# A change to a kernel

A Trainium2 kernel in raw Bass. Each change is traced through the code before it is run; then its result is given, and at the end why.

## The inputs

From the reference program:

~~~python
D_MODEL = 1024
BATCH = 1
SEQ = 1024
DEPTH = 1
CHUNK = 64
D_MIX = D_MODEL
SWA_HEADS = 8
SWA_KV_HEADS = 2
SWA_HEAD_DIM = 64
SWA_GROUP = SWA_HEADS // SWA_KV_HEADS
SWA_WIDTH = SWA_HEADS * SWA_HEAD_DIM
SWA_KV_WIDTH = SWA_KV_HEADS * SWA_HEAD_DIM
WINDOW = 128
WINDOW_CHUNKS = WINDOW // CHUNK
GLA_HEADS = 4
GLA_KEY_DIM = 64
GLA_VAL_DIM = 128
GLA_K_WIDTH = GLA_HEADS * GLA_KEY_DIM
GLA_V_WIDTH = GLA_HEADS * GLA_VAL_DIM
GLA_GATE_RANK = 16
GLA_TAU = 16.0
N_EXPERTS = 32
TOP_K = 4
D_FF_EXPERT = D_MODEL
SWIGLU_LIMIT = 7.0
SWIGLU_ALPHA = 1.702
EXPERT_BLOCK = 128
EPS = 1e-6
IN_SPLITS = (SWA_WIDTH, SWA_KV_WIDTH, SWA_KV_WIDTH, GLA_K_WIDTH, GLA_K_WIDTH, GLA_V_WIDTH, GLA_GATE_RANK, GLA_V_WIDTH)
D_IN_PROJ = sum(IN_SPLITS)
kernel_name = "hymba_gla_swa_sink_moe_adaln_block"
_drawn_inputs = setup_inputs
def setup_inputs(seed: int = 0) -> dict:
    key = jax.random.key(seed)
    ks = jax.random.split(key, 24)
    L, D, E, F = DEPTH, D_MODEL, N_EXPERTS, D_FF_EXPERT
    def nrm(k, shape, scale):
        return jax.random.normal(k, shape, jnp.float32) * scale
    return {
        "x": nrm(ks[0], (BATCH, SEQ, D), 1.0),
        "c": nrm(ks[1], (BATCH, D), 1.0),
        "norm1_g": 1.0 + nrm(ks[2], (L, D), 0.05),
        "w_ada": nrm(ks[3], (L, D, 6 * D), 0.5 * D ** -0.5),
        "b_ada": nrm(ks[4], (L, 6 * D), 0.02),
        "w_in": nrm(ks[5], (L, D, D_IN_PROJ), D ** -0.5),
        "q_norm_g": 1.0 + nrm(ks[6], (L, SWA_HEAD_DIM), 0.05),
        "k_norm_g": 1.0 + nrm(ks[7], (L, SWA_HEAD_DIM), 0.05),
        "sinks": nrm(ks[8], (L, SWA_HEADS), 0.5),
        "w_gla_gate2": nrm(ks[9], (L, GLA_GATE_RANK, GLA_K_WIDTH), GLA_GATE_RANK ** -0.5),
        "b_gla_gate": nrm(ks[10], (L, GLA_K_WIDTH), 0.1),
        "gla_norm_g": 1.0 + nrm(ks[11], (L, GLA_VAL_DIM), 0.05),
        "w_out": nrm(ks[12], (L, D_MIX, D), D_MIX ** -0.5),
        "norm2_g": 1.0 + nrm(ks[13], (L, D), 0.05),
        "w_router": nrm(ks[14], (L, D, E), D ** -0.5),
        "b_router": nrm(ks[15], (L, E), 0.01),
        "w_gate": nrm(ks[16], (L, E, D, F), D ** -0.5),
        "b_gate": nrm(ks[17], (L, E, F), 0.02),
        "w_up": nrm(ks[18], (L, E, D, F), D ** -0.5),
        "b_up": nrm(ks[19], (L, E, F), 0.02),
        "w_down": nrm(ks[20], (L, E, F, D), F ** -0.5),
        "b_down": nrm(ks[21], (L, E, D), 0.02),
    }
def setup_inputs(seed=0):
    import zlib
    import numpy as np
    out = dict(_drawn_inputs(seed))
    spreads = {}
    factors = {'norm1_g': 2.822,
     'q_norm_g': 7.469,
     'k_norm_g': 8.0,
     'sinks': 8.0,
     'b_gla_gate': 4.481,
     'gla_norm_g': 3.776,
     'b_router': 24.985,
     'b_gate': 34.066,
     'b_up': 47.561,
     'b_down': 34.093,
     'norm2_g': 3.872}
    for name, (base, spread) in spreads.items():
        noise = np.random.default_rng([zlib.crc32(name.encode()), seed]).standard_normal(out[name].shape)
        drawn = base * np.exp(spread * noise) if base else spread * noise
        out[name] = __import__('jax').numpy.asarray(drawn.astype(out[name].dtype))
    for name, factor in factors.items():
        out[name] = (out[name] * factor).astype(out[name].dtype)
    return out
~~~

## The kernel

This version passes the check below. Parts that the changes do not touch are left out, as marked.

~~~python
import math
from contextlib import ExitStack
import numpy as np
import concourse.bass as bass
from concourse import mybir
F32 = mybir.dt.float32
F32R = mybir.dt.float32r
I32 = mybir.dt.int32
U32 = mybir.dt.uint32
ALU = mybir.AluOpType
ACT = mybir.ActivationFunctionType
AX_X = mybir.AxisListType.X
P = 128
D = 1024
T = 1024
KT = D // P
NT = T // P
CH = 64
# ... lines 19 to 32 left out
NE, TOPK = 32, 4
LIMIT, ALPHA = 7.0, 1.702
NEG = -1.0e30
CAP = 192
CAP2 = CAP - P
MAXJ = (T - 1) // CAP
MAXOV = (T * TOPK) // CAP
MAIN = NE * CAP
SLOTS = (NE + MAXOV) * CAP
TABLE = SLOTS + CAP
# ... lines 43 to 45 left out
NRAW, NHL = 6, 4
LEAD = 3
assert 8 + LEAD == NCH - 1
POOL_CHUNKS = (1, 4, 7, 10)
ACOLS = 512
NA = 6 * D // ACOLS
EARLY = 5
# ... lines 53 to 60 stand in the diff
def constants():
    u = np.arange(P)[:, None]
    t = np.arange(P)[None, :]
    same = lambda b: (u // b) == (t // b)
    mid = BASE * (t // BASE) + BASE // 2 - 1
    base_q = ((u > mid) & (u <= t)).astype(np.float32) - ((u > t) & (u <= mid)).astype(np.float32)
    e = [base_q, (same(CH) & (u <= t)).astype(np.float32)]
# ... lines 68 to 70 left out
    e += [-base_q, (same(CH) & (u > t)).astype(np.float32)]
# ... lines 72 to 75 left out
    a = np.arange(CH)[:, None]
    j = np.arange(2 * CH)[None, :]
    dist = np.abs(CH + a - j).astype(np.float32)
    alibi = (-slopes[:, None, None] * dist).reshape(QH // 2, P, P).transpose(1, 0, 2)
    parts = {
        "ident": np.eye(P, dtype=np.float32),
        "ones": np.ones((P, P), np.float32),
        "before": (u < t).astype(np.float32),
# ... lines 84 to 87 left out
        "slot0": np.tile(np.arange(NE, dtype=np.float32) * CAP, (P, 1)),
        "over": np.tile(np.repeat(np.arange(MAXOV, dtype=np.float32), NE), (P, 1)),
        "token": (np.arange(NT)[None, :] * P + np.arange(P)[:, None]).astype(np.float32),
# ... lines 91 to 104 left out
class Steps:
    def __init__(self, eng, sem, tile, count):
        self.eng, self.sem, self.base, self.count, self.n = eng, sem, tile * count, count, 0
    def __call__(self, instruction, then_wait=True):
        instruction.then_inc(self.sem, 1)
        self.n += 1
        if then_wait:
            self.eng.wait_ge(self.sem, self.base + self.n)
    def end(self):
        assert self.n == self.count, (self.n, self.count)
def build(nc, a, out):
    ctx = ExitStack()
    with ctx:
        def sem(name):
            return ctx.enter_context(nc.semaphore(name))
        def sb(stack, name, shape, dt=F32):
            return stack.enter_context(nc.sbuf_tensor(name, shape, dt))
# ... lines 122 to 124 left out
        slot_dram = nc.dram_tensor("slot_dram", [TABLE, 1], I32, kind="Internal").ap()
        rows_dram = nc.dram_tensor("rows_dram", [SLOTS, D], F32, kind="Internal").ap()
        tr0, tr1, pj0, pj1, pj2, sa, s_b, gb = [
            ctx.enter_context(nc.psum_tensor(n, [P, 512], F32))
            for n in ("tr0", "tr1", "pj0", "pj1", "pj2", "sa", "s_b", "gb")]
        const = sb(ctx, "const", [P, CONST.shape[1]])
        late = sb(ctx, "late", [P, 8, ACOLS])
        onehot = sb(ctx, "onehot", [P, NT, TOPK, NE])
        weights = sb(ctx, "weights", [P, NT, TOPK])
        slot_all = sb(ctx, "slot_all", [P, NT * TOPK], I32)
        slot_main = sb(ctx, "slot_main", [P, NT * TOPK], I32)
        slot_over = sb(ctx, "slot_over", [P, NT * TOPK], I32)
        w_main = sb(ctx, "w_main", [P, NT * TOPK])
# ... lines 138 to 143 stand in the diff
            at, n = CONST_AT[name]
            return const[0:rows, at:at + n]
        ident = cst("ident")
        mix = ExitStack()
        sh1 = sb(mix, "sh1", [P, D])
        gs1 = sb(mix, "gs1", [P, D])
        g1, sh2, gs2, g2 = [late[:, 2 * i:2 * i + 2, :].rearrange("p a n -> p (a n)") for i in range(4)]
        c_act = sb(mix, "c_act", [P, KT])
# ... lines 152 to 170 left out
        qT = sb(early, "qT", [HD, 2, QH, CH])
        kTw = sb(early, "kTw", [HD, KVH, CH + P])
# ... lines 173 to 207 left out
        w_o = sb(mix, "w_o", [P, KT, D])
        y_in = [sb(mix, f"y_in{i}", [P, KT, P]) for i in range(2)]
        x_res = [sb(mix, f"x_res{i}", [P, D]) for i in range(2)]
        h2 = [sb(mix, f"h2_{i}", [P, D]) for i in range(2)]
        h2T = sb(mix, "h2T", [P, KT, P])
        w_r = sb(mix, "w_r", [P, KT, NE])
        n2_wide = sb(mix, "n2_wide", [P, D])
        br_wide = sb(mix, "br_wide", [P, NE])
        ss2 = sb(mix, "ss2", [P, 2])
        lg = sb(mix, "lg", [P, NE])
        top = sb(mix, "top", [P, 8])
        topi = sb(mix, "topi", [P, 8], U32)
        topf = sb(mix, "topf", [P, 4])
        tope = sb(mix, "tope", [P, 4])
        tops = sb(mix, "tops", [P, 2])
        zero_i = sb(mix, "zero_i", [P, TABLE // P], I32)
        chosen = sb(mix, "chosen", [P, NT, NE])
        prior = sb(mix, "prior", [P, NT + 1, NE])
        slotmap = sb(mix, "slotmap", [P, NT, NE])
        far = sb(mix, "far", [P, NT, NE])
        count = sb(mix, "count", [P, NE])
        more = sb(mix, "more", [P, MAXJ, NE])
        incl = sb(mix, "incl", [P, NE])
# ... lines 231 to 236 stand in the diff
        part_d = ExitStack()
        b_cols = sb(part_d, "b_cols", [P, 3, KT, NE])
        b_now = sb(part_d, "b_now", [P, 3, KT])
        slot_ids = sb(part_d, "slot_ids", [P, 2], I32)
        x_got = sb(part_d, "x_got", [P, 2, D])
        xT = sb(part_d, "xT", [P, KT, 2, CAP], F32R)
        g_sb = sb(part_d, "g_sb", [P, 2, CAP])
        u_sb = sb(part_d, "u_sb", [P, 2, CAP])
        sg_sb = sb(part_d, "sg_sb", [P, 2, CAP])
        av_sb = sb(part_d, "av_sb", [P, 2, CAP])
        actT = sb(part_d, "actT", [P, KT, 2, CAP], F32R)
        yT2 = sb(part_d, "yT2", [P, 4, 2, CAP])
# ... lines 249 to 254 left out
        raw = [sb(part_d, f"raw{i}", [P, KT, WCOLS]) for i in range(NRAW)]
        part_d.close()
        part_e = ExitStack()
        rows = [sb(part_e, f"rows{i}", [P, D]) for i in range(NROWS)]
# ... lines 259 to 292 left out
        wo_filled, x1_steps, x1_ready = sem("wo_filled"), sem("x1_steps"), sem("x1_ready")
        ss2_ready, r2_steps, r2_ready = sem("ss2_ready"), sem("r2_steps"), sem("r2_ready")
        h2_steps, h2_ready = sem("h2_steps"), sem("h2_ready")
        c_stored = [sem(f"c_stored{i}") for i in range(2)]
        h2t_filled, h2t_lo, h2t_hi, lg_filled = sem("h2t_filled"), sem("h2t_lo"), sem("h2t_hi"), sem("lg_filled")
# ... lines 298 to 304 stand in the diff
        hi_ready, lo_dve, lo_pool = sem("hi_ready"), sem("lo_dve"), sem("lo_pool")
        ids_loaded, x_gathered = sem("ids_loaded"), sem("x_gathered")
        xt_filled, xt_hi, xt_lo = sem("xt_filled"), sem("xt_hi"), sem("xt_lo")
        b_now_ready = sem("b_now_ready")
# ... lines 309 to 313 left out
        row_loaded = [sem(f"row_loaded{i}") for i in range(NROWS)]
# ... lines 315 to 318 left out
        block = ctx.enter_context(nc.Block())
        def apart(eng):
            eng.sem_inc(passed, 1)
        @block.sync
        def _(sp):
# ... lines 324 to 327 left out
            for i in range(EARLY):
# ... lines 329 to 333 left out
                if i == 1:
                    sp.dma_start(n1_wide[:], a["norm1_g"].broadcast_to([P, D])).then_inc(norms_loaded, 16)
# ... lines 336 to 340 left out
            sp.dma_start(bg_wide[:], a["b_gla_gate"].broadcast_to([P, GKW])).then_inc(small_loaded, 16)
            sp.dma_start(gn_wide[:], a["gla_norm_g"].broadcast_to([P, GV])).then_inc(small_loaded, 16)
            for half in range(2):
# ... lines 344 to 348 left out
                for chunk in range(2):
                    sp.dma_start(sink[lo:hi, 4 * chunk:4 * chunk + 4],
                                 a["sinks"].rearrange("a (j two) -> a two j", two=2)[:, half, :].broadcast_to([CH, 4]),
                                 allow_slow_non_contiguous=True).then_inc(small_loaded, 16)
            def load_x(n):
                sp.wait_ge(h_steps, n * 6 - 2)
                sp.dma_start(x_in[:], a["x"][0, bass.ds(n * P, P), :]).then_inc(x_loaded, 16)
            def store_y(m):
# ... lines 357 to 359 left out
                sp.dma_start(y_dram[bass.ds(m, 1)].rearrange("a p n -> (a p) n"),
                             yT[:].rearrange("p k t -> p (k t)")).then_inc(y_stored, 16)
            def load_late(j):
                wait(sp, mod_filled, EARLY + j if not isinstance(j, int) or j else 0)
                sp.dma_start(ada_late[:], w_ada[:, :, bass.ds(j * ACOLS + EARLY * ACOLS, ACOLS)]).then_inc(ada_loaded[0], 16)
                sp.dma_start(b_row_late[:], a["b_ada"][:, bass.ds(j * ACOLS + EARLY * ACOLS, ACOLS)]).then_inc(ada_loaded[0], 16)
# ... lines 366 to 368 left out
            with sp.Fori(0, NT - 3) as m:
# ... lines 370 to 378 left out
            sp.dma_start(br_wide[:], a["b_router"].broadcast_to([P, NE])).then_inc(rt_loaded, 16)
            sp.dma_start(n2_wide[:], a["norm2_g"].broadcast_to([P, D])).then_inc(rt_loaded, 16)
            def load_c(t, s):
                sp.dma_start(y_in[s][:].rearrange("p k t -> p (k t)"),
                             y_dram[bass.ds(t, 1)].rearrange("a p n -> (a p) n")).then_inc(yx_loaded[s], 16)
                sp.dma_start(x_res[s][:], a["x"][0, bass.ds(t * P, P), :]).then_inc(yx_loaded[s], 16)
# ... lines 385 to 390 left out
            last_b = [(la_ready, NT), (y_ready, NT), (s0_ready, NT)]
            def load_w(e, b, ci):
                which, c = chunk_of(ci)
                s = ci % NRAW
                g = b * NCH + ci - NRAW + 1
                if not (isinstance(g, int) and g <= 0):
                    wait_split(sp, b, ci - NRAW, g)
                src = w_of[which]
                src = src[bass.ds(e, 1)].rearrange("a (k p) n -> p (a k) n", p=P)
                sp.dma_start(raw[s][:], src[:, :, c * WCOLS:(c + 1) * WCOLS]).then_inc(raw_loaded[s], 16)
            def wait_split(eng, b, ci, g):
                eng.wait_ge(hi_ready, g)
                apart(eng)
                bb, cc = (b, ci) if ci >= 0 else (b - 1, ci + NCH)
                on_pool = sum(1 for x in range(cc + 1) if x in POOL_CHUNKS)
                pool_count = bb * len(POOL_CHUNKS) + on_pool
                dve_count = bb * (NCH - len(POOL_CHUNKS)) + (cc + 1 - on_pool)
                if cc in POOL_CHUNKS:
# ... lines 409 to 419 stand in the diff
                sp.wait_ge(h2_ready, t + 1)
                sp.dma_start(h2_dram[bass.ds(t * P, P), :], h2[s][:]).then_inc(c_stored[s], 16)
            with sp.Fori(0, NT // 2 - 1) as i:
                for s in range(2):
# ... lines 424 to 429 stand in the diff
            for s in range(2):
                sp.wait_ge(c_stored[s], 16 * NT)
            for j, name in enumerate(("b_gate", "b_up", "b_down")):
                sp.dma_start(b_rows[:, j, :], a[name][0]).then_inc(bias_loaded, 16)
            for ci in range(NRAW, NCH):
                load_w(0, 0, ci)
            with sp.Fori(1, NE) as b:
                for ci in range(NCH):
                    load_w(b, b, ci)
            sp.wait_ge(slots_ready, 2)
            further = sp.value_load(blocks[0:1, 1:2], min_val=0, max_val=MAXOV)
            with sp.If(further > 0):
                total = sp.value_load(blocks[0:1, 0:1], min_val=NE + 1, max_val=NE + MAXOV)
                with sp.Fori(NE, total) as b:
                    e = sp.value_load(expert_of[0:1, bass.ds(b, 1)], min_val=0, max_val=NE - 1)
                    for ci in range(NCH):
                        load_w(e, b, ci)
            with sp.Else():
                sp.nop()
# ... lines 449 to 460 left out
            def after_experts():
                n_blocks = sp.value_load(blocks[0:1, 0:1], min_val=NE, max_val=NE + MAXOV)
# ... lines 463 to 465 left out
                apart(sp)
            after_experts()
            with sp.If(further > 0):
# ... lines 469 to 474 left out
            with sp.Else():
# ... lines 476 to 478 left out
            sp.nop()
        @block.gpsimd
        def _(pool):
            for s in range(3):
                pool.wait_ge(mod_taken[s], EARLY_TAKEN[s])
            def norm_in(n):
                st = Steps(pool, h_steps, n, 6)
                st.n = 1
                pool.wait_ge(h_steps, n * 6 + 1)
                apart(pool)
                st(nc.gpsimd.tensor_scalar(ssx[:, 0:1], ssx[:, 0:1], 1.0 / D, EPS, ALU.mult, ALU.add))
                st(nc.gpsimd.tensor_tensor(ssx[:, 1:2], ssx[:, 0:1], cst("minus_half"), ALU.pow))
                apart(pool)
                st(nc.gpsimd.tensor_scalar(h[:], x_in[:], ssx[:, 1:2], None, ALU.mult))
                st(nc.gpsimd.tensor_tensor(h[:], h[:], gs1[:], ALU.mult))
                st(nc.gpsimd.tensor_tensor(h[:], h[:], sh1[:], ALU.add))
                st.end()
            def rq_pow(n):
                st = Steps(pool, rq_steps, n, 1)
                pool.wait_ge(ss_ready, n * 2 + 2)
                apart(pool)
                st(nc.gpsimd.tensor_scalar(rq[:], ssq[:], 1.0 / HD, EPS, ALU.mult, ALU.add))
                nc.gpsimd.tensor_tensor(rq[:], rq[:], cst("minus_half").broadcast_to([P, QH + KVH]), ALU.pow).then_inc(rq_ready, 1)
                st.end()
            def ro_pow(m):
                st = Steps(pool, ro_steps, m, 1)
                pool.wait_ge(so_ready, m + 1)
                apart(pool)
                st(nc.gpsimd.tensor_scalar(ro[:], sso[:], 1.0 / GV, EPS, ALU.mult, ALU.add))
                nc.gpsimd.tensor_tensor(ro[:], ro[:], cst("minus_half").broadcast_to([P, GH]), ALU.pow).then_inc(ro_ready, 1)
# ... lines 509 to 512 left out
            with pool.Fori(0, NT - 2) as m:
# ... lines 514 to 519 left out
            def r2_pow(t):
                st = Steps(pool, r2_steps, t, 1)
                pool.wait_ge(ss2_ready, t + 1)
                apart(pool)
                st(nc.gpsimd.tensor_scalar(ss2[:, 0:1], ss2[:, 0:1], 1.0 / D, EPS, ALU.mult, ALU.add))
                nc.gpsimd.tensor_tensor(ss2[:, 1:2], ss2[:, 0:1], cst("minus_half"), ALU.pow).then_inc(r2_ready, 1)
                st.end()
# ... lines 527 to 541 stand in the diff
                wait(pool, x_gathered, b * 32)
                pool.dma_start(slot_ids[:, 0:1], slot_dram[bass.ds(b * CAP, P), :]).then_inc(ids_loaded, 16)
                pool.dma_start(slot_ids[0:CAP2, 1:2], slot_dram[bass.ds(b * CAP + P, CAP2), :]).then_inc(ids_loaded, 16)
            def gather(b):
                pool.wait_ge(ids_loaded, b * 32 + 32)
                wait(pool, xt_filled, b * 4)
                apart(pool)
                nc.gpsimd.indirect_dma_start(x_got[:, 0, :], None, h2_dram,
                                             bass.IndirectOffsetOnAxis(slot_ids[:, 0:1], 0)).then_inc(x_gathered, 16)
                nc.gpsimd.indirect_dma_start(x_got[0:CAP2, 1, :], None, h2_dram,
                                             bass.IndirectOffsetOnAxis(slot_ids[0:CAP2, 1:2], 0)).then_inc(x_gathered, 16)
            load_ids(0)
# ... lines 554 to 559 stand in the diff
                    pool.wait_ge(hi_ready, b * NCH + ci + 1)
                    nc.gpsimd.tensor_tensor(w_lo[ci % NHL][:], raw[ci % NRAW][:], w_hi[ci % NHL][:].bitcast(F32),
                                            ALU.subtract).then_inc(lo_pool, 1)
                    if i == 0:
                        gather(b + 1)
            further = pool.value_load(blocks[0:1, 1:2], min_val=0, max_val=MAXOV)
# ... lines 566 to 568 left out
            apart(pool)
            def fetch(table, source, first):
                for j in range(NT * TOPK):
                    n = first + j
                    if n >= NROWS:
                        pool.wait_ge(row_used, n - NROWS + 1)
                    nc.gpsimd.indirect_dma_start(rows[n % NROWS][:], None, source,
                                                 bass.IndirectOffsetOnAxis(table[:, j:j + 1], 0)
                                                 ).then_inc(row_loaded[n % NROWS], 16)
            with pool.If(further > 0):
                fetch(slot_over, rows_dram, 0)
                fetch(slot_main, rows_dram[0:MAIN, :], NT * TOPK)
            with pool.Else():
                fetch(slot_main, rows_dram[0:MAIN, :], 0)
            pool.nop()
        @block.scalar
        def _(act):
# ... lines 586 to 610 left out
            def take_q(n):
                act.wait_ge(qk_filled, n + 1)
                wait(act, sc_filled, n)
                nc.scalar.activation(qT[:, :, 0:QH:2, :].rearrange("p c h t -> p h c t"),
                                     tr0[0:HD, :].rearrange("p (h c t) -> p h c t", t=CH, c=2),
                                     ACT.Copy, scale=qk_g[0:HD, 0:1])
                act.wait_ge(k_moved, n + 1)
                nc.scalar.activation(kTw[:, 0, CH:], sa[0:HD, 0:P], ACT.Copy,
# ... lines 619 to 630 left out
            def softplus(n):
                st = Steps(act, zl_steps, n, 1)
# ... lines 633 to 648 left out
            def take_pv(m):
                act.wait_ge(pv_filled, m + 1)
                wait(act, y_stored, m * 16)
                v = sa[0:HD, :].rearrange("p (h q) -> p h q", q=CH)
                nc.scalar.copy(yT[0:HD, 0:4, 0:CH], v[:, 0:QH:2, :])
                nc.scalar.copy(yT[HD:P, 0:4, 0:CH], v[:, 1:QH:2, :]).then_inc(pv_a, 1)
# ... lines 655 to 660 left out
            def take_kg(m):
                act.wait_ge(kg_filled, m + 1)
                for chunk in range(2):
                    rows_of = slice(chunk * CH, (chunk + 1) * CH)
# ... lines 665 to 676 left out
            def take_late(m):
                act.wait_ge(mod_filled, m + EARLY)
                apart(act)
                nc.scalar.copy(late[:, bass.ds(m, 1), :].rearrange("p a n -> p (a n)"), gb[:]).then_inc(mod_taken[0], 1)
# ... lines 681 to 741 left out
            act.wait_ge(slots_ready, 2)
# ... lines 743 to 746 left out
            def high_part(b, ci):
                act.wait_ge(raw_loaded[ci % NRAW], (b * (NCH // NRAW) + ci // NRAW + 1) * 16)
# ... lines 749 to 752 left out
                nc.scalar.copy(w_hi[ci % NHL][:], raw[ci % NRAW][:]).then_inc(hi_ready, 1)
            def x_high(b, q):
                act.wait_ge(xt_filled, b * 4 + q + 1)
                bank = (tr0, tr1)[q % 2]
                nc.scalar.copy(xT[:, 2 * q:2 * q + 2, 0, :],
                               bank[:, 0:2 * CAP].rearrange("p (k t) -> p k t", t=CAP)).then_inc(xt_hi, 1)
# ... lines 759 to 818 left out
            def store_rows(b):
                act.wait_ge(y_taken, b * 2 + 2)
                act.dma_start(rows_dram[bass.ds(b * CAP, P), :], y_out[:, 0, :]).then_inc(rows_stored, 16)
                act.dma_start(rows_dram[bass.ds(b * CAP + P, CAP2), :], y_out[0:CAP2, 1, :]).then_inc(rows_stored, 16)
            further = act.value_load(blocks[0:1, 1:2], min_val=0, max_val=MAXOV)
            with act.If(further > 0):
                for s in range(2):
                    act.wait_ge(c_stored[s], 16 * NT)
                for at_row in range(MAIN, SLOTS, T):
                    n = min(T, SLOTS - at_row)
                    act.dma_start(rows_dram[at_row:at_row + n, :], h2_dram[0:n, :]).then_inc(tail_filled, 16)
                act.wait_ge(tail_filled, 16 * math.ceil((SLOTS - MAIN) / T))
# ... lines 831 to 833 left out
            act.wait_ge(table_cleared, 16)
# ... lines 835 to 852 left out
        def _(dve):
# ... lines 854 to 860 left out
                ins = nc.vector.tensor_scalar(c_wide[:, k, :], cst("ones"), c_act[:, k:k + 1], None, ALU.mult)
# ... lines 862 to 873 left out
            for i in (2, 3):
                half = slice((i - 2) * ACOLS, (i - 1) * ACOLS)
                dve.wait_ge(mod_filled, i + 1)
                nc.vector.scalar_tensor_tensor(gs1[:, half], (pj0, pj1, pj2)[i % 3][:], 1.0, n1_wide[:, half],
                                               ALU.add, ALU.mult).then_inc(mod_taken[i % 3], 1)
# ... lines 879 to 894 left out
            def heads_squared(n):
                dve.wait_ge(sq_squared, n + 1)
                wait(dve, rq_ready, n)
                nc.vector.tensor_reduce(ssq[:, 0:QH], sqs[:, 0:QW].rearrange("p (h d) -> p h d", d=HD),
                                        AX_X, ALU.add).then_inc(ss_ready, 1)
            def keys_squared(n):
                dve.wait_ge(skv_squared, n + 1)
                nc.vector.tensor_reduce(ssq[:, QH:], sqs[:, QW:].rearrange("p (h d) -> p h d", d=HD),
                                        AX_X, ALU.add).then_inc(ss_ready, 1)
# ... lines 904 to 921 left out
            def take_qk(n):
                wait(dve, sc_filled, n)
                nc.vector.tensor_copy(kTw[:, :, 0:CH], kTw[:, :, P:P + CH]).then_inc(k_moved, 1)
# ... lines 925 to 956 left out
            def softmax_max(m):
# ... lines 958 to 965 left out
                nc.vector.tensor_tensor(stat[:, 2, :], sink[:], stat[:, 1, :], ALU.add).then_inc(max_ready, 1)
# ... lines 967 to 976 left out
            def take_pT(m):
                dve.wait_ge(pt_filled, m + 1)
                wait(dve, pv_filled, m)
                nc.vector.tensor_copy(pT[:, 1, :], s_b[:]).then_inc(pt_b, 1)
            def take_pv(m):
                dve.wait_ge(pv_filled, m + 1)
                wait(dve, y_stored, m * 16)
                v = s_b[0:HD, :].rearrange("p (h q) -> p h q", q=CH)
                nc.vector.tensor_copy(yT[0:HD, 0:4, CH:P], v[:, 0:QH:2, :])
                nc.vector.tensor_copy(yT[HD:P, 0:4, CH:P], v[:, 1:QH:2, :]).then_inc(pv_b, 1)
            def decayed(m, c):
# ... lines 988 to 991 left out
                nc.vector.tensor_tensor(qf[:, c], fac[:, 0:5, :],
                                        gqk[:, c, :].unsqueeze(1).broadcast_to([P, 5, P]), ALU.mult)
                nc.vector.tensor_copy(dec[:, c, :], fac[:, 1, CH - 1:P:CH])
                nc.vector.tensor_tensor(kf[:, c], fac[:, 2:7, :],
                                        gqk[:, 2 + c, :].unsqueeze(1).broadcast_to([P, 5, P]),
                                        ALU.mult).then_inc(qkf_ready, 1)
            def scores_within(m, hd):
# ... lines 999 to 1006 left out
                nc.vector.tensor_tensor(sc[:, hd % 2, :], bank[:], cst("mask"), ALU.mult).then_inc(at_masked, 1)
                dve.wait_ge(at_masked, m * 4 + hd + 1)
                nc.vector.tensor_reduce(at[:, hd, :], sc[:, hd % 2, :].rearrange("p (l t) -> p t l", t=P),
                                        AX_X, ALU.add).then_inc(at_ready, 1)
            def state_mid(m):
                dve.wait_ge(dl_filled, m + 1)
                wait(dve, s0_ready, m)
                for c in range(2):
                    ins = nc.vector.scalar_tensor_tensor(s1[:, c, :], s0[:, c, :], dec[:, c, 0:1],
                                                         s_b[:, (2 * c) * GV:(2 * c + 1) * GV], ALU.mult, ALU.add)
                ins.then_inc(s1_ready, 1)
            def state_end(m):
                dve.wait_ge(o_filled, m + 1)
                dve.wait_ge(s1_ready, m + 1)
                for c in range(2):
                    ins = nc.vector.scalar_tensor_tensor(s0[:, c, :], s1[:, c, :], dec[:, c, 1:2],
                                                         s_b[:, (2 * c + 1) * GV:(2 * c + 2) * GV], ALU.mult, ALU.add)
# ... lines 1024 to 1033 left out
            def late_product(j):
                st = Steps(dve, fma_steps, j + 1, KT - 1)
                dve.wait_ge(ada_loaded[0], j * 32 + 32 * (EARLY_TAKEN[0] + 1))
                st(nc.vector.tensor_scalar(ada_late[:, 0, :], ada_late[:, 0, :], c_act[:, 0:1], None, ALU.mult))
                for k in range(1, KT):
                    ins = nc.vector.scalar_tensor_tensor(ada_late[:, 0, :], ada_late[:, k, :], c_act[:, k:k + 1],
                                                         ada_late[:, 0, :], ALU.mult, ALU.add)
# ... lines 1041 to 1084 left out
            with dve.Fori(1, NT - 1) as m:
                mixer_tile(m, True)
                apart(dve)
            mixer_tile(NT - 1, False)
            def residual(t, s):
                st = Steps(dve, x1_steps, t, 1)
# ... lines 1091 to 1097 left out
                nc.vector.tensor_tensor(x_res[s][:], x_res[s][:], h2[s][:], ALU.add).then_inc(x1_ready, 1)
                st.end()
            def norm_out(t, s):
                st = Steps(dve, h2_steps, t, 1)
                dve.wait_ge(r2_ready, t + 1)
                st(nc.vector.scalar_tensor_tensor(h2[s][:], x_res[s][:], ss2[:, 1:2], gs2, ALU.mult, ALU.mult))
                nc.vector.tensor_tensor(h2[s][:], h2[s][:], sh2, ALU.add).then_inc(h2_ready, 1)
                st.end()
            def take_h2T(t):
# ... lines 1107 to 1113 stand in the diff
                apart(dve)
                st(nc.vector.max(top[:], lg[:]))
                wait(dve, tope_ready, t)
                nc.vector.tensor_scalar(topf[:], top[:, 0:4], top[:, 0:1], None, ALU.subtract).then_inc(top_ready, 1)
                st(nc.vector.max_index(topi[:], top[:], lg[:]))
                dve.wait_ge(tope_ready, t + 1)
                st(nc.vector.tensor_copy(topf[:], topi[:, 0:4]))
                st(nc.vector.tensor_tensor(onehot[:, bass.ds(t, 1)].rearrange("p a k e -> p (a k) e"),
                                           topf[:].unsqueeze(2).broadcast_to([P, TOPK, NE]),
                                           cst("experts").unsqueeze(1).broadcast_to([P, TOPK, NE]), ALU.is_equal), False)
# ... lines 1124 to 1132 stand in the diff
            norm_out(0, 0)
            residual(1, 1)
            take_h2T(0)
            norm_out(1, 1)
            choose(0)
            with dve.Fori(1, NT // 2) as i:
                for s in range(2):
                    t = i * 2 + s
# ... lines 1141 to 1156 stand in the diff
            st(nc.vector.tensor_scalar(more[:, 0, :], count[:], float(CAP), None, ALU.is_gt))
            for j in range(1, MAXJ):
                st(nc.vector.scalar_tensor_tensor(more[:, j, :], count[:], float(CAP * (j + 1)), more[:, j - 1, :],
                                                  ALU.is_gt, ALU.add))
            st(nc.vector.tensor_tensor_scan(incl[:], cst("ones")[:, 0:NE], more[:, MAXJ - 1, :], 0.0, ALU.mult, ALU.add))
            st(nc.vector.tensor_tensor(base2[:, 0, :], incl[:], more[:, MAXJ - 1, :], ALU.subtract))
            st(nc.vector.tensor_scalar(base2[:, 0, :], base2[:, 0, :], float(CAP), float((NE - 1) * CAP), ALU.mult, ALU.add))
            st(nc.vector.tensor_tensor(base2[:, 1, :], base2[:, 0, :], cst("slot0"), ALU.subtract))
            st(nc.vector.tensor_scalar(far[:], slotmap[:], float(CAP), None, ALU.is_ge))
            st(nc.vector.tensor_tensor(far[:], far[:], base2[:, 1, :].unsqueeze(1).broadcast_to([P, NT, NE]), ALU.mult))
            st(nc.vector.tensor_tensor(slotmap[:], slotmap[:],
                                       cst("slot0").unsqueeze(1).broadcast_to([P, NT, NE]), ALU.add))
            st(nc.vector.tensor_tensor(slotmap[:], slotmap[:], far[:], ALU.add))
            for t in range(NT):
                st(nc.vector.tensor_tensor(picked[:, t * TOPK:(t + 1) * TOPK, :], onehot[:, t],
                                           slotmap[:, t, :].unsqueeze(1).broadcast_to([P, TOPK, NE]), ALU.mult), t == NT - 1)
            st(nc.vector.tensor_reduce(slotf[:, 0, :], picked[:], AX_X, ALU.add))
            st(nc.vector.tensor_copy(slot_all[:], slotf[:, 0, :]))
            nc.vector.tensor_scalar(slotf[:, 1, :], slotf[:, 0, :], float(MAIN - 1), None, ALU.min).then_inc(slots_ready, 1)
            dve.wait_ge(slots_ready, 1)
            w_all = weights[:].rearrange("p t k -> p (t k)")
            st(nc.vector.tensor_copy(slot_main[:], slotf[:, 1, :]), False)
            st(nc.vector.tensor_scalar(slotf[:, 2, :], slotf[:, 0, :], float(MAIN), None, ALU.is_ge))
# ... lines 1180 to 1183 left out
            for i, more_than in enumerate((NE, 0, NE - 1)):
                st(nc.vector.tensor_scalar(blocks[:, i:i + 1], incl[0:1, NE - 1:NE], float(more_than), None, ALU.add), i == 2)
            st(nc.vector.tensor_scalar(wide_of[:, 0:NE], count[0:1, :], float(WIDTHS[0]), None, ALU.is_gt))
            st(nc.vector.scalar_tensor_tensor(wide_of[:, 0:NE], count[0:1, :], float(WIDTHS[1]), wide_of[:, 0:NE],
                                              ALU.is_gt, ALU.add), False)
            st(nc.vector.memset(wide_of[:, NE:], len(WIDTHS) - 1), False)
            st(nc.vector.tensor_tensor(ovf[:], incl[0:1, :].unsqueeze(1).broadcast_to([1, MAXOV, NE]),
                                       cst("over", 1).rearrange("p (b e) -> p b e", e=NE), ALU.is_le))
            st(nc.vector.tensor_reduce(ovs[:], ovf[:], AX_X, ALU.add))
            st(nc.vector.tensor_scalar(ovs[:], ovs[:], float(NE - 1), None, ALU.min))
            st(nc.vector.tensor_copy(expert_of[:, 0:NE], cst("experts", 1)), False)
            nc.vector.tensor_copy(expert_of[:, NE:], ovs[:]).then_inc(slots_ready, 1)
            dve.wait_ge(slots_ready, 2)
            n_blocks = dve.value_load(blocks[0:1, 0:1], min_val=NE, max_val=NE + MAXOV)
            dve.wait_ge(bias_ready, 1)
            def low_part(b, ci):
# ... lines 1200 to 1202 left out
                nc.vector.tensor_tensor(w_lo[ci % NHL][:], raw[ci % NRAW][:], w_hi[ci % NHL][:].bitcast(F32),
                                        ALU.subtract).then_inc(lo_dve, 1)
            def x_low(b, q):
                dve.wait_ge(xt_hi, b * 4 + q + 1)
                bank = (tr0, tr1)[q % 2]
                nc.vector.tensor_tensor(xT[:, 2 * q:2 * q + 2, 1, :],
                                        bank[:, 0:2 * CAP].rearrange("p (k t) -> p k t", t=CAP),
                                        xT[:, 2 * q:2 * q + 2, 0, :].bitcast(F32), ALU.subtract).then_inc(xt_lo, 1)
            def biases(b):
                e = dve.value_load(expert_of[0:1, bass.ds(b, 1)], min_val=0, max_val=NE - 1)
                nc.vector.tensor_copy(b_now[:], b_cols[:, :, :, bass.ds(e, 1)].rearrange("p j k e -> p j (k e)")
# ... lines 1214 to 1216 left out
            def add_left(b, q, dst):
                dve.wait_ge(up_right, b * 16 + q + 1)
                nc.vector.tensor_tensor(dst, m_banks[q % 4][:, 0:CAP], dst, ALU.add).then_inc(up_taken, 1)
# ... lines 1220 to 1236 left out
            def take_down(b, pair):
                for f in range(2):
# ... lines 1239 to 1241 left out
                    nc.vector.tensor_tensor(dst, m_banks[q % 4][:, 0:CAP], dst, ALU.add).then_inc(down_taken, 1)
# ... lines 1243 to 1276 left out
            with dve.Fori(1, n_blocks) as b:
                last_part(b - 1, b, True)
                first_part(b)
            last = dve.value_load(blocks[0:1, 2:3], min_val=NE - 1, max_val=NE + MAXOV - 1)
            last_part(last, n_blocks, False)
            further = dve.value_load(blocks[0:1, 1:2], min_val=0, max_val=MAXOV)
            dve.wait_ge(rows_stored, n_blocks * 32)
            apart(dve)
            def combine(w, first):
                for t in range(NT):
# ... lines 1287 to 1291 left out
                    for k in range(TOPK):
# ... lines 1293 to 1295 left out
                        dve.wait_ge(row_loaded[j % NROWS], 16 * (j // NROWS + 1))
# ... lines 1297 to 1313 left out
        def _(pe):
            pe.wait_ge(c_wide_ready, 1)
            for i in range(EARLY):
# ... lines 1317 to 1319 left out
                nc.tensor.matmul(bank[:], cst("ones", 1), b_row[i % 3][:], start=True, stop=False)
                if i % 3 == 2:
                    pe.wait_ge(fma_ready, i // 3 + 1)
                    nc.tensor.matmul(bank[:], cst("ones"), fma[:], start=False, stop=True).then_inc(mod_filled, 1)
# ... lines 1324 to 1379 left out
            def forget(n):
                pe.wait_ge(skv_squared, n + 1)
                wait(pe, s0_ready, n)
                nc.tensor.matmul(s_b[:, 0:GKW], glrT[:], w_g2[:], start=True, stop=True).then_inc(z_filled, 1)
# ... lines 1384 to 1410 left out
            def decay_sums(m, c):
# ... lines 1412 to 1414 left out
                nc.tensor.matmul(gb[:], la[:, c * P:(c + 1) * P], cst("steps")[:, 0:512], start=True, stop=True)
                nc.tensor.matmul(tr1[:, 0:3 * P], la[:, c * P:(c + 1) * P], cst("steps")[:, 512:NF * P],
# ... lines 1417 to 1434 left out
            def state_terms(m):
# ... lines 1436 to 1438 left out
                for c in range(2):
                    for chunk in range(2):
                        for hh in range(2):
                            ins = nc.tensor.matmul(
                                s_b[hh * GK:(hh + 1) * GK, (2 * c + chunk) * GV:(2 * c + chunk + 1) * GV],
# ... lines 1444 to 1447 left out
            def linear_out(m):
# ... lines 1449 to 1451 left out
                for hd in (0, 2, 1, 3):
# ... lines 1453 to 1458 left out
                    for chunk, state in enumerate((s0, s1)):
                        ins = nc.tensor.matmul(sa[chunk * CH:(chunk + 1) * CH, col],
                                               qf[lo:lo + GK, c, 1, chunk * CH:(chunk + 1) * CH],
# ... lines 1462 to 1469 left out
            def late_sum(m):
                pe.wait_ge(fma_ready, m + 1)
                pe.wait_ge(at_masked, m * 4)
                nc.tensor.matmul(gb[:], cst("ones", 1), b_row_late[:], start=True, stop=False)
                nc.tensor.matmul(gb[:], cst("ones"), ada_late[:, 0, :], start=False, stop=True).then_inc(mod_filled, 1)
# ... lines 1475 to 1535 left out
            with pe.Fori(1, NT - 1) as m:
                mixer_tile(m, True)
            mixer_tile(NT - 1, False)
            transpose_y(NT - 1)
            def transpose_h2(t, s):
                pe.wait_ge(h2_ready, t + 1)
                for k in range(KT):
# ... lines 1543 to 1548 stand in the diff
                for k in range(KT):
                    ins = nc.tensor.matmul(gb[:, 0:NE], h2T[:, k, :], w_r[:, k, :], start=(k == 0), stop=(k == KT - 1))
                ins.then_inc(lg_filled, 1)
            pe.wait_ge(y_ready, NT)
            pe.wait_ge(yT_ready, NT)
            pe.wait_ge(at_masked, NT * 4)
            for half in range(2):
                project_out(1, 1, half)
            transpose_h2(0, 0)
            with pe.Fori(1, NT // 2) as i:
                for s in range(2):
# ... lines 1560 to 1570 stand in the diff
                             start=False, stop=True)
            nc.tensor.matmul(pj1[:, 0:NE], cst("ones"), prior[:, NT, :], start=True, stop=True).then_inc(rank_filled, 1)
            m_banks = (pj0, pj1, pj2, sa)
            pe.wait_ge(slots_ready, 2)
            pe.wait_ge(bias_loaded, 48)
# ... lines 1576 to 1586 left out
            def transpose_x(b, q):
# ... lines 1588 to 1593 left out
                for kk in range(2):
                    k = 2 * q + kk
                    nc.tensor.transpose(bank[:, kk * CAP:kk * CAP + P], x_got[:, 0, k * P:(k + 1) * P], ident)
                    ins = nc.tensor.transpose(bank[:, kk * CAP + P:(kk + 1) * CAP],
# ... lines 1598 to 1606 left out
            def products(b, ci, moving, width, ks=range(KT)):
                if ks[0] == 0:
                    split_ready(b, ci)
                for f in range(WCOLS // P):
# ... lines 1611 to 1614 left out
                    both = bank[:, 0:2 * CAP].rearrange("p (two t) -> p two t", two=2)[:, :, 0:width]
# ... lines 1616 to 1623 left out
            def transpose_rows(b, pair):
# ... lines 1625 to 1627 left out
                for f in range(2):
                    col = ((pair % 2) * 2 + f) * P
                    nc.tensor.transpose(s_b[:, col:col + P], yT2[:, pair, f, 0:P], ident)
                    ins = nc.tensor.transpose(gb[0:CAP2, col:col + P], yT2[:, pair, f, P:CAP], ident)
                ins.then_inc(yt2_filled, 1)
            def all_products(b, width, before=None):
                for ci in range(8):
                    products(b, ci, xT, width)
                    if ci < 2 and before is not None:
                        transpose_rows(before, 2 + ci)
# ... lines 1638 to 1653 left out
            n_blocks = pe.value_load(blocks[0:1, 0:1], min_val=NE, max_val=NE + MAXOV)
            pe.wait_ge(bias_ready, 1)
            pe.wait_ge(xt_lo, 4)
            all_products(0, CAP)
            with pe.Fori(1, n_blocks) as b:
                pe.wait_ge(xt_lo, b * 4 + 4)
                wide = pe.value_load(wide_of[0:1, bass.ds(b, 1)], min_val=0, max_val=len(WIDTHS) - 1)
                with pe.If(wide > 0):
                    with pe.If(wide > 1):
                        all_products(b, WIDTHS[2], b - 1)
                    with pe.Else():
                        all_products(b, WIDTHS[1], b - 1)
                with pe.Else():
                    all_products(b, WIDTHS[0], b - 1)
            last = pe.value_load(blocks[0:1, 2:3], min_val=NE - 1, max_val=NE + MAXOV - 1)
# ... lines 1669 to 1688 left out
~~~

## The check

Each version is built for the chip and then run in the instruction-level simulator with its race detector on. The run must end, and the outputs must be finite and agree with the reference within bounds. A version can fail by a data race, a semaphore race, a deadlock, NaN or inf, wrong values, a read of memory that it has not written, or a refusal by the build. The simulator fills memory that was never written with NaN and refuses most reads of bytes that still belong to an earlier tile.

## Change 1, to the kernel above

~~~diff
--- before.py
+++ after.py
@@ -53,8 +53,8 @@
 EARLY_TAKEN = [len(range(s, EARLY, 3)) for s in range(3)]
 assert NA - EARLY == NT - 1
 WIDTHS = (136, 160, CAP)
-NROWS = 6
-CHOSEN_AT = 3 + NT
+NROWS = 4
+CHOOSE, PLACE = 8, 6
 assert TABLE % P == 0
 LEVELS = (32, 16, 8)
 BASE = 8
@@ -138,6 +138,8 @@
         w_over = sb(ctx, "w_over", [P, NT * TOPK])
         blocks = sb(ctx, "blocks", [1, 3], I32)
         token_i = sb(ctx, "token_i", [P, NT], I32)
+        now_i = sb(ctx, "now_i", [P, TOPK], I32)
+        now_token = sb(ctx, "now_token", [P, 1], I32)
         expert_of = sb(ctx, "expert_of", [1, NE + MAXOV], I32)
         wide_of = sb(ctx, "wide_of", [1, NE + MAXOV], I32)
         def cst(name, rows=P):
@@ -231,6 +233,9 @@
         base2 = sb(mix, "base2", [P, 2, NE])
         picked = sb(mix, "picked", [P, NT * TOPK, NE])
         slotf = sb(mix, "slotf", [P, 4, NT * TOPK])
+        now = sb(mix, "now", [P, 2, NE])
+        now_picked = sb(mix, "now_picked", [P, TOPK, NE])
+        now_slot = sb(mix, "now_slot", [P, TOPK])
         ovf = sb(mix, "ovf", [1, MAXOV, NE])
         ovs = sb(mix, "ovs", [1, MAXOV])
         mix.close()
@@ -298,7 +303,7 @@
         lg_steps, top_ready, tope_ready = sem("lg_steps"), sem("top_ready"), sem("tope_ready")
         table_zero, table_cleared, ct_steps, rank_filled = (
             sem("table_zero"), sem("table_cleared"), sem("ct_steps"), sem("rank_filled"))
-        tail_filled = sem("tail_filled")
+        tail_filled, ranked, slots_now = sem("tail_filled"), sem("ranked"), sem("slots_now")
         slots_ready, table_written = sem("slots_ready"), sem("table_written")
         bias_loaded, bias_filled, bias_ready = sem("bias_loaded"), sem("bias_filled"), sem("bias_ready")
         raw_loaded = [sem(f"raw_loaded{i}") for i in range(NRAW)]
@@ -409,11 +414,7 @@
                     eng.wait_ge(lo_pool, pool_count)
                 else:
                     eng.wait_ge(lo_dve, dve_count)
-            for sm, v in last_b:
-                sp.wait_ge(sm, v)
             sp.wait_ge(y_stored, 16 * NT)
-            for ci in range(NRAW):
-                load_w(0, 0, ci)
             def store_c(t, s):
                 sp.wait_ge(x1_ready, t + 1)
                 sp.dma_start(x1_dram[bass.ds(t * P, P), :], x_res[s][:]).then_inc(c_stored[s], 16)
@@ -424,6 +425,10 @@
                     store_c(i * 2 + s, s)
                     sp.wait_ge(c_stored[s], i * 32 + 32)
                     load_c(i * 2 + s + 2, s)
+            for sm, v in last_b:
+                sp.wait_ge(sm, v)
+            for ci in range(NRAW):
+                load_w(0, 0, ci)
             for s in range(2):
                 store_c(NT - 2 + s, s)
             sp.wait_ge(slots_ready, 1)
@@ -527,15 +532,25 @@
             pool.wait_ge(wo_filled, 1)
             nc.gpsimd.memset(zero_i[:], 0).then_inc(table_zero, 1)
             pool.wait_ge(table_zero, 1)
-            pool.dma_start(slot_dram.rearrange("(p n) a -> p (n a)", p=P), zero_i[:]).then_inc(table_cleared, 16)
-            with pool.Fori(0, NT) as t:
+            table = slot_dram.rearrange("(p n) a -> p (n a)", p=P)
+            pool.dma_start(table[0:CH, :], zero_i[0:CH, :]).then_inc(table_cleared, 16)
+            pool.dma_start(table[CH:, :], zero_i[CH:, :]).then_inc(table_written, 16)
+            pool.wait_ge(table_cleared, 16)
+            pool.wait_ge(table_written, 16)
+            def place(t):
+                pool.wait_ge(slots_now, t + 1)
+                apart(pool)
+                for k in range(TOPK):
+                    nc.gpsimd.indirect_dma_start(slot_dram, bass.IndirectOffsetOnAxis(now_i[:, k:k + 1], 0),
+                                                 now_token[:], None).then_inc(table_written, 16)
+            for t in range(3):
                 r2_pow(t)
-            pool.wait_ge(table_cleared, 16)
-            pool.wait_ge(slots_ready, 1)
-            for j in range(NT * TOPK):
-                nc.gpsimd.indirect_dma_start(slot_dram, bass.IndirectOffsetOnAxis(slot_all[:, j:j + 1], 0),
-                                             token_i[:, j // TOPK:j // TOPK + 1], None).then_inc(table_written, 16)
-            pool.wait_ge(table_written, 16 * NT * TOPK)
+            with pool.Fori(3, NT) as t:
+                r2_pow(t)
+                place(t - 3)
+            for t in range(NT - 3, NT):
+                place(t)
+            pool.wait_ge(table_written, 16 + 16 * NT * TOPK)
             for s in range(2):
                 pool.wait_ge(c_stored[s], 16 * NT)
             def load_ids(b):
@@ -554,6 +569,15 @@
             gather(0)
             pool.wait_ge(slots_ready, 2)
             n_blocks = pool.value_load(blocks[0:1, 0:1], min_val=NE, max_val=NE + MAXOV)
+            further = pool.value_load(blocks[0:1, 1:2], min_val=0, max_val=MAXOV)
+            with pool.If(further > 0):
+                for j in range(NT * TOPK):
+                    nc.gpsimd.indirect_dma_start(slot_dram, bass.IndirectOffsetOnAxis(slot_all[:, j:j + 1], 0),
+                                                 token_i[:, j // TOPK:j // TOPK + 1], None).then_inc(table_written, 16)
+                pool.wait_ge(table_written, 16 + 32 * NT * TOPK)
+                pool.nop()
+            with pool.Else():
+                pool.nop()
             with pool.Fori(0, n_blocks) as b:
                 load_ids(b + 1)
                 for i, ci in enumerate(POOL_CHUNKS):
@@ -1107,7 +1131,7 @@
                 dve.wait_ge(h2t_filled, t + 1)
                 nc.vector.tensor_copy(h2T[:, 4:8, :].rearrange("p k t -> p (k t)"), tr1[:]).then_inc(h2t_hi, 1)
             def choose(t):
-                st = Steps(dve, lg_steps, t, 6)
+                st = Steps(dve, lg_steps, t, CHOOSE + PLACE)
                 dve.wait_ge(lg_filled, t + 1)
                 dve.wait_ge(rt_loaded, 64)
                 st(nc.vector.tensor_tensor(lg[:], gb[:, 0:NE], br_wide[:], ALU.add))
@@ -1124,9 +1148,29 @@
                 st(nc.vector.reciprocal(tops[:, 1:2], tops[:, 0:1]))
                 nc.vector.tensor_scalar(weights[:, bass.ds(t, 1)].rearrange("p a k -> p (a k)"), tope[:],
                                         tops[:, 1:2], None, ALU.mult)
+                st(nc.vector.tensor_reduce(chosen[:, bass.ds(t, 1)].rearrange("p a e -> p (a e)"),
+                                           onehot[:, bass.ds(t, 1)].rearrange("p a k e -> p (a e) k"), AX_X, ALU.add))
+                st(nc.vector.tensor_tensor(prior[:, bass.ds(t + 1, 1)], prior[:, bass.ds(t, 1)],
+                                           chosen[:, bass.ds(t, 1)], ALU.add))
+                assert st.n == CHOOSE
+            def slots_of_tile(t):
+                st = Steps(dve, lg_steps, t, CHOOSE + PLACE)
+                st.n = CHOOSE
+                dve.wait_ge(ranked, t + 1)
+                st(nc.vector.tensor_scalar(now[:, 0, :], s_b[:, 0:NE], float(CAP), float(2 * TABLE), ALU.is_ge, ALU.mult), False)
+                st(nc.vector.tensor_tensor(now[:, 1, :], s_b[:, 0:NE], cst("slot0"), ALU.add))
+                st(nc.vector.tensor_tensor(now[:, 1, :], now[:, 1, :], now[:, 0, :], ALU.add))
+                st(nc.vector.tensor_tensor(now_picked[:], onehot[:, bass.ds(t, 1)].rearrange("p a k e -> p (a k) e"),
+                                           now[:, 1, :].unsqueeze(1).broadcast_to([P, TOPK, NE]), ALU.mult))
+                st(nc.vector.tensor_reduce(now_slot[:], now_picked[:], AX_X, ALU.add))
+                dve.wait_ge(table_written, t * 16 * TOPK + 16)
+                apart(dve)
+                st(nc.vector.tensor_copy(now_token[:], cst("token")[:, bass.ds(t, 1)]), False)
+                nc.vector.tensor_scalar(now_i[:], now_slot[:], float(TABLE - 1), None, ALU.min).then_inc(slots_now, 1)
                 st.end()
             dve.wait_ge(mod_taken[0], EARLY_TAKEN[0] + NT - 1)
             dve.wait_ge(rt_loaded, 64)
+            nc.vector.memset(prior[:, 0, :], 0.0)
             nc.vector.scalar_tensor_tensor(gs2, gs2, 1.0, n2_wide[:], ALU.add, ALU.mult).then_inc(init_ready, 1)
             dve.wait_ge(init_ready, 4)
             residual(0, 0)
@@ -1141,16 +1185,14 @@
                     residual(t, s)
                     take_h2T(t - 1)
                     norm_out(t, s)
+                    slots_of_tile(t - 2)
                     choose(t - 1)
             take_h2T(NT - 1)
+            slots_of_tile(NT - 2)
             choose(NT - 1)
+            slots_of_tile(NT - 1)
             st = Steps(dve, ct_steps, 0, 0)
             st(nc.vector.tensor_copy(token_i[:], cst("token")), False)
-            st(nc.vector.memset(prior[:, 0, :], 0.0), False)
-            st(nc.vector.tensor_reduce(chosen[:], onehot[:].rearrange("p t k e -> p t e k"), AX_X, ALU.add))
-            for t in range(NT):
-                st(nc.vector.tensor_tensor(prior[:, t + 1, :], prior[:, t, :], chosen[:, t, :], ALU.add))
-            assert st.n == CHOSEN_AT
             dve.wait_ge(rank_filled, 1)
             st(nc.vector.tensor_copy(count[:], pj1[:, 0:NE]), False)
             st(nc.vector.tensor_copy(slotmap[:].rearrange("p t e -> p (t e)"), pj0[:, 0:NT * NE]))
@@ -1543,6 +1585,12 @@
                     ins = nc.tensor.transpose((tr0, tr1)[k // 4][:, (k % 4) * P:(k % 4 + 1) * P],
                                               h2[s][:, k * P:(k + 1) * P], ident)
                 ins.then_inc(h2t_filled, 1)
+            def rank(t):
+                pe.wait_ge(lg_steps, t * (CHOOSE + PLACE) + CHOOSE)
+                nc.tensor.matmul(s_b[:, 0:NE], cst("before"), chosen[:, bass.ds(t, 1)].rearrange("p a e -> p (a e)"),
+                                 start=True, stop=False)
+                nc.tensor.matmul(s_b[:, 0:NE], cst("ones"), prior[:, bass.ds(t, 1)].rearrange("p a e -> p (a e)"),
+                                 start=False, stop=True).then_inc(ranked, 1)
             def router(t):
                 pe.wait_ge(h2t_lo, t + 1)
                 pe.wait_ge(h2t_hi, t + 1)
@@ -1560,11 +1608,13 @@
                     project_out(i * 2 + s, s, 0)
                     router(i * 2 + s - 2)
                     project_out(i * 2 + s, s, 1)
+                    rank(i * 2 + s - 2)
                     transpose_h2(i * 2 + s - 1, 1 - s)
             router(NT - 2)
             transpose_h2(NT - 1, 1)
+            rank(NT - 2)
             router(NT - 1)
-            pe.wait_ge(ct_steps, CHOSEN_AT)
+            rank(NT - 1)
             nc.tensor.matmul(pj0[:, 0:NT * NE], cst("before"), chosen[:].rearrange("p t e -> p (t e)"),
                              start=True, stop=False)
             nc.tensor.matmul(pj0[:, 0:NT * NE], cst("ones"), prior[:, 0:NT, :].rearrange("p t e -> p (t e)"),
~~~

### Trace

1. The hunks in order.
 - Constants: NROWS goes 6 to 4; CHOSEN_AT becomes CHOOSE=8, PLACE=6.
 - SBUF: now_i and now_token in ctx; now, now_picked, now_slot in mix.
 - Semaphores: ranked, slots_now.
 - sync: the `last_b` waits and the first six `load_w` move behind the store_c/load_c loop.
 - gpsimd: the table clear becomes two DMAs, on table_cleared and table_written; place(t) scatters per tile; the wait on slots_ready 1 goes; an If on further rewrites the table.
 - vector: choose gains chosen and prior; slots_of_tile is new; the memset of prior[:,0] moves earlier.
 - tensor: rank(t) writes s_b; the CHOSEN_AT wait goes.

2. Does lg_steps still count right? choose had 6 steps and gains the reduce and the add, so 8, as `assert st.n == CHOOSE` says. slots_of_tile counts tensor_scalar, add, add, multiply, reduce and token copy: 6, and `st.end()` sees 14. DVE order: choose(0) takes it to 8; trip t=2 runs slots_of_tile(0) to 14, then choose(1) from base 14 to 22. Trip t=5 runs slots_of_tile(3), 50 to 56, then choose(4) to 64. The tail is slots(6) to 98, choose(7) to 106, slots(7) to 112. The counts agree.

3. Does s_b get overwritten while read? rank(t) waits for t*14+8. For rank(1) that is 22, which lies beyond 14, the end of slots_of_tile(0), whose s_b reads were waited at step 11. Both readers are on DVE and each has one PSUM input, the other being SBUF, which the Trainium skill's PSUM page requires. Earlier mixer users of s_b lie behind the y and choose(0) chain. The banks of project_out are in lines left out; nothing printed puts it on s_b.

4. Can PE and DVE block each other? rank(0) needs choose(0), which DVE runs before its loop and which, of PE's work in this trip, needs only router(0). DVE at t=2 then needs transpose_h2(1), and ranked 1 for slots(0); both come. At t=3 router(1) precedes rank(1), and choose(1) is the last thing in DVE trip 2. At the end: router(6), transpose_h2(7), rank(6), router(7), rank(7) against choose(6), take_h2T(7), slots(6), choose(7), slots(7). No cycle appears.

5. And with the Pool? It runs r2_pow(0..2), then r2_pow(3), place(0). DVE trip 2 needs r2_ready 3 and for slots(0) table_written 16, given by the second clear. DVE trip 3 needs r2_pow(3) in norm_out(3), then slots(1) waits for 80, which place(0) supplies with slots_now 1 already there. Trip 7: r2_pow(7), place(4), and slots(5) wants 16+320. After the loop place(5) serves slots(6) at 400, place(6) serves slots(7) at 464. That closes too.

6. Can table_written be met by the wrong DMAs? At slots(t) at most the clear and places 0..t-1 have been issued, since place(t) needs slots_now t+1. Their total is exactly 16+64t, the awaited value, so every DMA has landed. The DMA page warns of partial counts for a shared semaphore; a full total avoids that. Final: 16+16*32=528; with the rewrite 16+32*32=1040.

7. Are now_i and now_token reused safely? Both are written only after that wait, so the previous scatters have finished reading. now_token carries an lg_steps increment not waited, while slots_now sits on the following now_i write. DVE is a strict FIFO queue by the Trainium skill's PSUM page, and the release carries the earlier write as take_pv's two copies do with pv_b. now_slot was waited at step 13.

8. Are the values right? rank gives before^T·chosen[t] + ones·prior[t], the rank of each token in its expert. prior[:,0] is zeroed before init_ready and the wait on 4; prior[t+1] = prior[t] + chosen[t]. A rank at or above 192 gains 2*TABLE=20736, then min gives 10367, a padding row past SLOTS=10176. On a chip duplicate writes there leave one token number, which is a valid index if ever read, though the DMA page asks for unique indices within one DMA. Ordinary slots are rank + slot0, the same as the final slotmap. Overflowing experts are rewritten by the If from slot_all, after slots_ready 2 and before load_ids(1). load_ids(0) may precede it, but block 0 main rows are already right.

9. What did the removed waits protect? Without CHOSEN_AT, PE writes pj0 after rank(7), which waited for 106; that covers chosen[7], prior[8] and all residual reads. Without slots_ready 1, Pool does load_ids(0) and gather(0) while DVE still computes the slot map. slot_ids and x_got sit near the start of part_d, about 3 to 11 KiB, over sh1, gs1, c_act and what follows, whose printed readers ended before slots_now 8. h2_dram is complete by c_stored 128. slot_all is read only behind slots_ready 2.

10. Does moving raw loads break anything? load_w(0,0,ci) for ci<6 has no wait (g<=0), `last_b` still precedes it, and ACT reads raw only after slots_ready 2. The loop's load_c writes y_in and x_res, already filled before `last_b` in the old order. New mix tensors add 784 bytes per partition; whether raw overlies that end rests on lines left out.

11. Remaining legality: NROWS=4 gives fetch `n - NROWS + 1` and combine `j % NROWS` together; the row_used increments are left out. Rearranges merging a size-1 axis resemble `p j k e -> p j (k e)`. The clear halves split 128 rows at 64, sources and targets match. router(t) reuse of gb still follows take_h2T(t), itself after choose(t-1). The earlier memset of prior could overlie early mixer bytes; the layout lines do not show it.

12. No fault follows from the printed lines. The riskiest access is the reuse of now_i under scatters in flight, closed by `dve.wait_ge(table_written, t * 16 * TOPK + 16)`; the residue of doubt is address overlap of prior, now and raw. The forecast is a pass.

Verdict before the run: it passes the check (chance of passing: 77 in 100).

### Result

The version passed the check.

## Why change 1 passed

A near version failed with a data race:

~~~text
RaceCondition: Single-core race (core 0)
WRITE(w_hi0) without proper synchronization with prior op READ(now_token) that updates table_written to 528, but this WRITE only waited on table_written >= 464. The prior op is SDMA packets on SWDGE queue 0 (qPoolDynamic) engines 0,1,2,3,4,5,6,7,8,9,10,11,12,13,14,15 (#33 on engine 0).
Prior Instruction I-881 :  PL DMACopy out=[dt.int32@slot_dram_set:[[1, 10368], [1, 1]]] in=[dt.int32@now_token_set:[[1, 128], [1, 1]], dt.int32@now_i_set+3:[[4, 128], [1, 1]], R[Pool_last_index_879]] queue=qPoolDynamic mode=Copy oob_is_err=True cce_op=AluOpType.bypass single_packet=False ant_dge_precooked=False  update:S[table_written]+=16
[cut]
~~~

From that version to this one:

~~~diff
--- before.py
+++ after.py
@@ -139,4 +139,6 @@
         blocks = sb(ctx, "blocks", [1, 3], I32)
         token_i = sb(ctx, "token_i", [P, NT], I32)
+        now_i = sb(ctx, "now_i", [P, TOPK], I32)
+        now_token = sb(ctx, "now_token", [P, 1], I32)
         expert_of = sb(ctx, "expert_of", [1, NE + MAXOV], I32)
         wide_of = sb(ctx, "wide_of", [1, NE + MAXOV], I32)
@@ -235,6 +237,4 @@
         now_picked = sb(mix, "now_picked", [P, TOPK, NE])
         now_slot = sb(mix, "now_slot", [P, TOPK])
-        now_i = sb(mix, "now_i", [P, TOPK], I32)
-        now_token = sb(mix, "now_token", [P, 1], I32)
         ovf = sb(mix, "ovf", [1, MAXOV, NE])
         ovs = sb(mix, "ovs", [1, MAXOV])
~~~

The place most easily broken is the lifetime of `now_i` and `now_token` after tile 7. `slots_of_tile(7)` waits `table_written` for 7*64+16 = 464, then raises `slots_now` to 8; place(7) then adds four scatters, up to 528. The vector engine goes on to `slots_ready` 2 without waiting for 528. `act.wait_ge(slots_ready, 2)` is the printed gate before ACT's weight copies, so only Pool's `pool.wait_ge(table_written, 16 + 16 * NT * TOPK)` sees the last scatters finish, and it does not hold ACT.

The near version put both tensors in `mix`, whose bytes are used again after `mix.close()`. Its message says exactly this: WRITE(w_hi0) waited only for 464, while the READ(now_token) raises the count to 528. The writer is likely `nc.scalar.copy(w_hi[ci % NHL][:], ...)`; the allocation of `w_hi` is left out.

Here `now_i = sb(ctx, ...)` and `now_token = sb(ctx, ...)` give them bytes of their own for the whole kernel, so no later tensor overlies them. The rule, from the message and the code: a DMA source must not be overwritten by another engine before something that this engine waits for proves the DMA complete, as the DMA's own semaphore total would here.

On a chip. No chip run of this version is shown, and a pass in the simulator leaves that open.

The trace in hindsight. Step 7, with step 6's counts, closes reuse from tile to tile, and step 1 records that the two tensors are in ctx. No step asks what that scope is for.

False: step 3, "whose s_b reads were waited at step 11": they are steps 9 and 10, and the wait is at 10. In the same step, "the other being SBUF" fits only the add with `slot0`: the `tensor_scalar` has `s_b` as its one tensor input.

Incomplete, not false: step 12, that the reuse under scatters in flight is "closed by" the vector wait. That holds for each rewrite of `now_i`, but the last wait reaches 464, not 528; the ctx placement is what protects the source of the last four scatters.

Steps 3, 10 and 11 rest partly on left-out lines. The pass settles, for the checker only, the doubt about addresses of prior, now and raw.

To carry over. When a change adds DMA sources reused per iteration, check the last iteration too: find what waits for the final DMA total, and whether the source's bytes are freed to another engine's tensor before that wait.
